# A change to a kernel

A Trainium2 kernel in raw Bass for eight cores. Each change is traced through the code before it is run; then its result is given, and at the end why.

## The inputs

From the reference program:

~~~python
D_MODEL = 1024
BATCH = 16
SEQ = 256
DEPTH = 2
DEC_BATCH = 2
DEC_SEQ = 1024
GRID_W = 64
N_RET_HEADS = 4
RET_DK = 128
RET_DV = 256
RET_CHUNK = 128
N_GMLP_GROUPS = 4
GMLP_CH = 128
GMLP_CHUNK = 128
RET_QK_W = N_RET_HEADS * RET_DK
RET_V_W = N_RET_HEADS * RET_DV
GMLP_W = N_GMLP_GROUPS * GMLP_CH
EVEN_IN_W = 2 * RET_QK_W + 2 * RET_V_W + 2 * GMLP_W
EVEN_OUT_W = RET_V_W + GMLP_W
CONV_CH = D_MODEL
CONV_K = 3
D_FF = 4 * D_MODEL
N_MOD = 6
EPS = 1e-6
def setup_inputs(seed: int = 0) -> dict:
    key = jax.random.key(seed)
    ks = jax.random.split(key, 32)
    nrm = lambda k, shape, s: jax.random.normal(k, shape, jnp.float32) * s
    d = D_MODEL
    inp = {}
    inp["x_prompt"] = nrm(ks[0], (BATCH, SEQ, d), 1.0)
    inp["x_sample"] = nrm(ks[1], (DEC_BATCH, DEC_SEQ, d), 1.0)
    inp["state_l0_ret"] = nrm(ks[2], (DEC_BATCH, 2, N_RET_HEADS, RET_DK, RET_DV), 0.5)
    inp["c"] = nrm(ks[3], (DEC_BATCH, d), 1.0)
    inp["c_ctx"] = nrm(ks[4], (d,), 1.0)
    inp["l0_norm1"] = 1.0 + nrm(ks[5], (d,), 0.1)
    inp["l0_w_in"] = nrm(ks[6], (d, EVEN_IN_W), d ** -0.5)
    inp["l0_ret_decay_exp"] = (5.0 + jnp.arange(N_RET_HEADS, dtype=jnp.float32))[None, :] + nrm(ks[7], (2, N_RET_HEADS), 0.1)
    inp["l0_gmlp_ws"] = nrm(ks[8], (N_GMLP_GROUPS, GMLP_CHUNK, GMLP_CHUNK), GMLP_CHUNK ** -0.5)
    inp["l0_gmlp_b"] = 1.0 + nrm(ks[9], (N_GMLP_GROUPS, GMLP_CHUNK), 0.1)
    inp["l0_w_out"] = nrm(ks[10], (EVEN_OUT_W, d), EVEN_OUT_W ** -0.5)
    inp["l0_norm2"] = 1.0 + nrm(ks[11], (d,), 0.1)
    inp["l0_w_mod"] = nrm(ks[12], (d, N_MOD * d), 0.5 * d ** -0.5)
    inp["l0_b_mod"] = nrm(ks[13], (N_MOD * d,), 0.02)
    inp["l0_ffn_w1"] = nrm(ks[14], (d, D_FF), d ** -0.5)
    inp["l0_ffn_w2"] = nrm(ks[15], (D_FF, d), D_FF ** -0.5)
    inp["l1_norm1"] = 1.0 + nrm(ks[16], (d,), 0.1)
    inp["l1_w_in"] = nrm(ks[17], (d, 3 * CONV_CH), d ** -0.5)
    inp["l1_conv_w"] = nrm(ks[18], (CONV_K, CONV_CH), CONV_K ** -0.5)
    inp["l1_w_out"] = nrm(ks[19], (CONV_CH, d), CONV_CH ** -0.5)
    inp["l1_norm2"] = 1.0 + nrm(ks[20], (d,), 0.1)
    inp["l1_w_mod"] = nrm(ks[21], (d, N_MOD * d), 0.5 * d ** -0.5)
    inp["l1_b_mod"] = nrm(ks[22], (N_MOD * d,), 0.02)
    inp["l1_ffn_w1"] = nrm(ks[23], (d, D_FF), d ** -0.5)
    inp["l1_ffn_w2"] = nrm(ks[24], (D_FF, d), D_FF ** -0.5)
    inp["final_norm"] = 1.0 + nrm(ks[25], (d,), 0.1)
    return inp
~~~

## The kernel

This version passes the check below. Parts that the changes do not touch are left out, as marked.

~~~python
import numpy as np
import concourse.bass as bass
import concourse.mybir as mybir
from concourse.bass_utils import run_bass_kernel_spmd
F32 = mybir.dt.float32
BF16 = mybir.dt.bfloat16
AF = mybir.ActivationFunctionType
OP = mybir.AluOpType
D = 1024
NT = 768
HW = 784
EPS = 1e-6
NSLOT = 8
# ... lines 14 to 18 left out
class Sig:
# ... lines 20 to 24 left out
    def up(self, *key, by=1):
        self.n += by
        self.counts[(self.name,) + key] = self.n
        return self.h, by
    def at(self, *key):
        return self.h, self.counts.get((self.name,) + key, 1)
    def mark(self, *key):
        self.counts[(self.name,) + key] = self.n
# ... lines 33 to 36 left out
    _build(bass.Bass("TRN2", target_bir_lowering=False), counts)
    nc = bass.Bass("TRN2", target_bir_lowering=False)
    _build(nc, counts)
    return nc
# ... lines 41 to 49 stand in the diff
    s += [("in0", 0, IN0[p]) for p in ("q", "k", "u", "v0", "v1", "z", "g0", "g1")]
    s += [("mod",) + MODS_GATE[m] for m in sorted(MODS_GATE)]
    for b in range(4):
        s.append(("out0", 0, b))
        if b in (0, 1):
            s.append(("mod",) + MODS_OUT0[2 * b + 1])
    for l in (0, 1):
        if l == 1:
            placed = 0
            for m in range(8):
                while placed < (3 * m + 2) // 4 + 1:
                    s.append(("in1", 1, placed))
                    placed += 1
                if m in MODS_IN1:
                    s.append(("mod",) + MODS_IN1[m])
            s += [("out1", 1, b) for b in range(2)]
        for b in range(8):
            s.append(("w1", l, b))
            if b in MODS_W1[l]:
                s.append(("mod",) + MODS_W1[l][b])
        for m in range(8):
            s.append(("w2", l, m))
            if l == 0 and m in MODS_W2:
# ... lines 73 to 78 stand in the diff
        return nc.dram_tensor(name, list(shape), F32, kind="ExternalInput").ap()
    xin = din("xin", [128, 8, NT])
    xoth = din("xoth", [3, 128, 8, 256])
    s0 = din("s0", [128, 8, 256])
# ... lines 83 to 92 left out
    for l in (0, 1):
        W[("mod", l)] = din(f"l{l}_w_mod", [12, 128, 4096])
        W[("w1", l)] = din(f"l{l}_ffn_w1", [8, 128, 4096])
        W[("w2", l)] = din(f"l{l}_ffn_w2", [8, 128, 4096])
# ... lines 97 to 100 left out
    y_out = nc.dram_tensor("y", [D, NT], F32, kind="ExternalOutput").ap()
    ns_out = nc.dram_tensor("ns", [2, 2, 4, 128, 256], F32, kind="ExternalOutput").ap()
    pos = {"at": (nc.sbuf_base + 63) // 64 * 64}
    def sb(name, shape, dt=F32):
        size = 4 if dt == F32 else 2
        for n in shape[1:]:
            size *= n
        t = nc.alloc_sbuf_tensor_at(name, list(shape), dt, offset=pos["at"])
        pos["at"] += (size + 31) // 32 * 32
        assert pos["at"] <= 229368, (name, pos["at"])
        return t
    xT = sb("xT", [128, 8, NT])
    hT = sb("hT", [128, 8, HW], BF16)
    ring = [sb(f"ring{i}", [128, 4096], BF16) for i in range(NSLOT)]
    ident = sb("ident", [128, 128])
    ones_bf = sb("ones_bf", [128, 128], BF16)
    vecAT = sb("vecAT", [128, 96])
    vecBT = sb("vecBT", [128, 80])
    scT = sb("scT", [128, 8, 2], BF16)
    mod = [sb(f"mod{l}", [128, 48, 2]) for l in (0, 1)]
    Amod = sb("Amod", [128, 4, 8, 2])
# ... lines 122 to 183 left out
    pos["at"] = base
    aT = sb("aT", [128, 32, NT], BF16)
    rl = sb("rl", [128, 2, NT])
    dg = sb("dg", [128, 24, 128], BF16)
# ... lines 188 to 193 stand in the diff
    mm = Sig(nc, "matmuls_done", counts)
    ac = Sig(nc, "activations_done", counts)
    ve = Sig(nc, "vector_done", counts)
    po = Sig(nc, "power_done", counts)
    slot = [Sig(nc, f"slot{i}_filled", counts) for i in range(NSLOT)]
    ld = {n: Sig(nc, f"{n}_loaded", counts) for n in
          ("ident", "vA", "vB", "tri", "qrow", "rde", "cols", "gws", "gb", "s0", "xo0", "xo1") + tuple(f"x{k}" for k in range(8))}
    st_ns = [Sig(nc, f"state{i}_stored", counts) for i in range(3)]
    st_y = Sig(nc, "y_stored", counts)
    stream, free_order = weight_stream()
    NP = len(stream)
    where = {}
    fill = {}
    for i, key in enumerate(stream):
        s = i if i < NSLOT else where[free_order[i - NSLOT]]
        where[key] = s
        fill[key] = sum(1 for k in stream[:i] if where[k] == s) + 1
    def piece_ready(key):
        return slot[where[key]].h, 16 * fill[key]
    def piece(key):
        nk, cw = SHAPE[key[0]]
        return ring[where[key]][:, 0:nk * cw].rearrange("p (k n) -> p k n", k=nk)
# ... lines 216 to 218 left out
    def wait_phase(e, phase, *sigs):
        for s in sigs:
            if counts.get((s.name, "level", phase), 0):
                e.wait_ge(*s.at("level", phase))
    def sp_program(sp):
        sp.dma_start(out=vecAT[:, :], in_=vecA[:, :]).then_inc(*ld["vA"].up(0, by=16))
# ... lines 225 to 231 left out
        sp.dma_start(out=ident[:, :], in_=ident_d[:, :]).then_inc(*ld["ident"].up(0, by=16))
# ... lines 233 to 245 left out
        for j in range(8):
            sp.wait_ge(*ac.at("S_final", j))
            sp.dma_start(out=ns_out[j // 4, :, j % 4].rearrange("d p e -> p d e"), in_=Sfp[:, j % 3, :, :]).then_inc(*st_ns[j % 3].up(j, by=16))
# ... lines 249 to 254 left out
        for j in (5, 6, 7):
            sp.wait_ge(*st_ns[j % 3].at(j))
    def pool_program(pool):
        def load(i):
            if i == 0:
                for k in range(8):
                    pool.wait_ge(*ld[f"x{k}"].at(0))
# ... lines 262 to 268 stand in the diff
            pool.dma_start(out=ring[where[stream[i]]][:, 0:n], in_=src).then_inc(*slot[where[stream[i]]].up(i, by=16))
        for i in range(17):
            load(i)
            if i == 11:
                pool.dma_start(out=wsT[:, :, :], in_=gws[:, :, :]).then_inc(*ld["gws"].up(0, by=16))
        for t in range(6):
# ... lines 275 to 278 left out
            pool.tensor_tensor(bst[:, r, 11:12], bst[:, r, 10:11], mhalf[:, 0:1], OP.pow).then_inc(*po.up("z_rstd", t))
# ... lines 280 to 283 left out
    def pe_program(pe):
        readers = {b: [] for b in range(8)}
        def claim(b):
            for s in readers[b]:
                pe.wait_ge(*s)
            readers[b] = []
        def group(out, pairs):
            n = len(pairs)
            for i, (l, r) in enumerate(pairs):
                inst = pe.matmul(out, l, r, start=(i == 0), stop=(i == n - 1))
            return inst
        def transposes(items):
            for o, i_, n in items:
                inst = pe.transpose(o, i_, ident[0:n, 0:n])
            return inst
        def stats(n, k):
            if k == 0:
                claim(6)
                claim(7)
# ... lines 303 to 305 left out
            if k == 7:
                readers[6] = [ac.at("ln", n, 0)]
                readers[7] = [ac.at("ln", n, 1)]
        def modulation(l, which, half, b):
            key = ("mod", l, which, half)
            pe.wait_ge(*piece_ready(key))
            claim(b)
            w = piece(key)
            for j in range(4):
                inst = group(PS[b][:, 2 * j:2 * j + 2], [(w[:, k, j * 128:(j + 1) * 128], scT[:, k, :]) for k in range(8)])
            inst.then_inc(*mm.up("piece", key))
# ... lines 317 to 320 left out
        pe.wait_ge(*ac.at("cond"))
        for i, which in enumerate((1, 0)):
# ... lines 323 to 337 left out
        pe.wait_ge(*piece_ready(("in0", 0, IN0["q"])))
        w = piece(("in0", 0, IN0["q"]))
        for k in range(8):
            pe.wait_ge(*ac.at("h", 0, k))
            pe.wait_ge(*ve.at("h", 0, k))
            for m in range(4):
                for gi in (1, 0):
                    a, b_, c = GRPS[gi]
                    inst = pe.matmul(PS[2 * m + gi][:, 0:b_ - a], w[:, k, m * 128:(m + 1) * 128], hT[:, k, a:b_], start=(k == 0), stop=(k == 7))
                    if k == 7:
                        inst.then_inc(*mm.up("q", m, gi))
# ... lines 349 to 352 left out
        def turned(m):
            b = 6 + m % 2
            claim(b)
            if m == 0:
                pe.wait_ge(*ld["ident"].at(0))
            pe.wait_ge(*ac.at("kf", m))
            for t in range(4):
                inst = pe.transpose(PS[b][:, t * 128:(t + 1) * 128], kf[:, m % 2, t * 128:(t + 1) * 128], ident[:, :])
            inst.then_inc(*mm.up("kt", m))
# ... lines 362 to 377 left out
        pe.wait_ge(*piece_ready(("in0", 0, IN0["k"])))
# ... lines 379 to 385 left out
        pe.wait_ge(*piece_ready(("in0", 0, IN0["u"])))
# ... lines 387 to 394 left out
        def other_kv(t):
# ... lines 396 to 404 left out
            for hv in range(2):
                if t == 0:
                    pe.wait_ge(*piece_ready(("in0", 0, IN0[f"v{hv}"])))
# ... lines 408 to 410 left out
        def other_states(t):
# ... lines 412 to 417 left out
            for h in range(4):
                pe.matmul(PS[4 + h][:, 0:256], kso[:, r, 0, h * 128:(h + 1) * 128], vo[:, r, h * 256:(h + 1) * 256],
                          start=(t == 0), stop=(t == 5), skip_group_check=True)
                inst = pe.matmul(PS[4 + h][:, 256:512], kso[:, r, 1, h * 128:(h + 1) * 128], vo[:, r, h * 256:(h + 1) * 256],
                                 start=False, stop=(t == 5), skip_group_check=True)
                if t == 5:
                    inst.then_inc(*mm.up("So", 5, h))
            if t < 5:
                inst.then_inc(*mm.up("So", t))
# ... lines 427 to 438 left out
        def scores(j):
# ... lines 440 to 444 left out
            for jt in range(2):
                inst = pe.matmul(PS[4][:, jt * 256:(jt + 1) * 256], kT[:, h, s * 256 + jt * 128:s * 256 + (jt + 1) * 128],
                                 qT[:, h, s * 256:(s + 1) * 256], start=True, stop=True)
            inst.then_inc(*mm.up("scores", j))
            readers[4] = [ve.at("PT", j)]
        def out_T(j):
# ... lines 451 to 458 left out
            for et in range(2):
# ... lines 460 to 464 left out
                inst = group(PS[b][:, et * 256:(et + 1) * 256], terms)
            inst.then_inc(*mm.up("o", j))
            readers[b] = [ve.at("onorm", j)]
        def final_state(j):
# ... lines 469 to 471 left out
            for d in range(2):
                inst = group(PS[b][:, d * 256:(d + 1) * 256], [(ksc[:, 2 * s + jt, d, h * 128:(h + 1) * 128],
                                                                v_tok[:, 2 * s + jt, h * 256:(h + 1) * 256]) for jt in range(2)])
            inst.then_inc(*mm.up("S_final", j))
# ... lines 476 to 500 left out
        pe.wait_ge(*piece_ready(("in0", 0, IN0["z"])))
# ... lines 502 to 513 left out
        readers[7] = [ac.at("rln", 11)]
        def spatial(t):
            b = 2 + t % 2
            claim(b)
# ... lines 518 to 520 left out
            for g in range(4):
                inst = pe.matmul(PS[b][:, g * 128:(g + 1) * 128], zn[:, t % 2, g * 128:(g + 1) * 128], wsT[:, g, :], start=True, stop=True)
            inst.then_inc(*mm.up("sv", t))
            readers[b] = [ve.at("gm", t)]
# ... lines 525 to 527 left out
        mm.mark("piece", ("in0", 0, IN0["z"]))
        for m in range(8):
            p = f"g{m // 4}"
            if m % 4 == 0:
                pe.wait_ge(*piece_ready(("in0", 0, IN0[p])))
            b = gbank[("g", m)]
            standing(p, ("g", m), m, b)
            for gi in range(2):
                readers[b + gi] = [ve.at("gate", m, gi)]
            if m % 4 == 3:
                mm.mark("piece", ("in0", 0, IN0[p]))
            if m < 3:
                spatial(m + 3)
            if m in MODS_GATE:
                modulation(*MODS_GATE[m], gbank[("mod",) + MODS_GATE[m]])
        phase_end("gate", mm)
        def chunk(key, gi, w, m, rhs, width, ks, first, last):
            b = pbank[key] + gi
            if first:
                claim(b)
            for k in ks:
                inst = pe.matmul(PS[b][:, 0:width], w[:, k, m * 128:(m + 1) * 128], rhs(k), start=(first and k == ks[0]),
                                 stop=(last and k == ks[-1]))
            if last:
                inst.then_inc(*mm.up(*key, gi))
        hA, hB = (lambda k: hT[:, k, 0:512]), (lambda k: hT[:, k, 512:770])
        aA, aB = (lambda k: aT[:, k, 0:512]), (lambda k: aT[:, k, 512:768])
        mA, mB = (lambda k: mixT[:, k, 0:512]), (lambda k: mixT[:, k, 512:768])
        nA, nB = (lambda k: mix1T[:, k, 0:512]), (lambda k: mix1T[:, k, 512:768])
        def from_h(key, w, m, ks, first, last):
# ... lines 558 to 566 stand in the diff
        def first_two(n, keys, ws, ms):
            pe.wait_ge(*ve.at("sh", n))
            pe.wait_ge(*ac.at("h", n, 6, 0))
            for key, w, m in zip(keys, ws, ms):
# ... lines 571 to 576 left out
        pe.wait_ge(*piece_ready(("out0", 0, 0)))
        w = piece(("out0", 0, 0))
        pe.wait_ge(*ve.at("gm", 5))
        pe.wait_ge(*ve.at("mix", 6))
        for mg in range(2):
# ... lines 582 to 584 left out
        for mg in range(2):
            chunk(("out0", mg), 1, w, mg, mB, 256, order[11:], False, True)
            chunk(("out0", mg), 0, w, mg, mA, 512, order[11:], False, True)
        for mg in range(8):
            key = ("out0", mg)
            pk = ("out0", 0, mg // 2)
            if mg >= 2:
                if mg % 2 == 0:
                    pe.wait_ge(*piece_ready(pk))
                chunk(key, 1, piece(pk), mg % 2, mB, 256, order, True, True)
                chunk(key, 0, piece(pk), mg % 2, mA, 512, order, True, True)
            freed(key, lambda gi: ve.at("x", 1, mg, gi))
            if mg % 2 == 1:
                mm.mark("piece", pk)
# ... lines 599 to 604 stand in the diff
            first_two(n, [("w1", l, 0), ("w1", l, 1)], [w, w], [0, 1])
            for m in range(32):
                key = ("w1", l, m)
                pk = ("w1", l, m // 4)
                if m >= 2:
                    if m % 4 == 0:
                        pe.wait_ge(*piece_ready(pk))
                    from_h(key, piece(pk), m % 4, list(range(8)), True, True)
# ... lines 613 to 619 stand in the diff
            pe.wait_ge(*piece_ready(key))
            w = piece(key)
            if mg == 0:
                pe.wait_ge(*ac.at("a", 0, 27))
# ... lines 624 to 632 left out
            mm.mark("piece", key)
            if mg > 0:
                stats(2, mg - 1)
            mod_behind(MODS_W2, mg)
        def conv(m):
            r = m % 2
            pe.wait_ge(*ve.at("xc", m, 0))
            for gi in (1, 0):
                a, b_, c = GRPS[gi]
                b = pbank[("conv", m)] + gi
                nseg, n = SEGS[gi]
                claim(b)
                pe.matmul(PS[b][:, 0:b_ - a], dg[:, 8 + m, :], xc[:, r, a:b_], start=True, stop=False)
                for s in range(nseg):
                    o0 = s * n
                    pe.matmul(PS[b][:, o0 + 1:o0 + n], dg[:, m, :], xc[:, r, a + o0:a + o0 + n - 1], start=False, stop=False)
                    inst = pe.matmul(PS[b][:, o0:o0 + n - 1], dg[:, 16 + m, :], xc[:, r, a + o0 + 1:a + o0 + n], start=False,
                                     stop=(s == nseg - 1))
                inst.then_inc(*mm.up("conv", m, gi))
            freed(("conv", m), lambda gi: ve.at("mix1", m, gi))
        pe.wait_ge(*piece_ready(("in1", 1, 0)))
        w = piece(("in1", 1, 0))
        first_two(2, [("cg", 0), ("hv", 0)], [w, w], [0, 1])
        for m in range(8):
            for j, part in enumerate(("cg", "hv", "bg")):
# ... lines 658 to 660 left out
                if u >= 2:
                    if u % 4 == 0:
                        pe.wait_ge(*piece_ready(pk))
# ... lines 664 to 670 left out
        pe.wait_ge(*piece_ready(("out1", 1, 0)))
        w = piece(("out1", 1, 0))
        pe.wait_ge(*ve.at("mix1", 6, 0))
        for mg in range(2):
# ... lines 675 to 679 left out
        for mg in range(2):
            chunk(("out1", mg), 1, w, mg, nB, 256, [7], False, True)
            chunk(("out1", mg), 0, w, mg, nA, 512, [7], False, True)
        for mg in range(8):
            key = ("out1", mg)
            pk = ("out1", 1, mg // 4)
            if mg == 4:
                pe.wait_ge(*piece_ready(pk))
# ... lines 688 to 705 left out
        for gi in range(2):
            for mg in range(8):
# ... lines 708 to 710 left out
                if gi == 0:
                    pe.wait_ge(*piece_ready(pk))
                w = piece(pk)
                a, b_, c = GRPS[gi]
                for k in range(32):
                    if gi == 0 and mg == 0 and k in (0, 28, 30):
                        pe.wait_ge(*ac.at("a", 1, {0: 27, 28: 29, 30: 31}[k]))
                    inst = pe.matmul(PS[b][:, 0:b_ - a], w[:, k, :], aT[:, k, a:b_], start=(k == 0), stop=(k == 31))
                inst.then_inc(*mm.up("w2", 1, mg, gi))
# ... lines 720 to 725 left out
    def act_program(act):
        act.wait_ge(*ld["vB"].at(0))
        for c in range(2):
            act.activation(scT[:, :, c], vecBT[:, 40 + 8 * c:48 + 8 * c], AF.Silu).then_inc(*ac.up("cond"))
# ... lines 730 to 733 left out
        def inv_rms(n, gi, *ss):
            a, b_, c = GRPS[gi]
            act.wait_ge(*mm.at("ss", n, 7, *ss))
            act.activation(rstd[:, a:b_], PS[6 + gi][:, 0:b_ - a], AF.Ln, scale=1.0 / D, bias=EPS).then_inc(*ac.up("ln", n, gi))
# ... lines 738 to 767 left out
        act.wait_ge(*ve.at("Amod", 0, 0, 1))
        act.wait_ge(*ve.at("mod", 0, 0, 1))
        for k in range(8):
            act.wait_ge(*ve.at("xr", k))
            act.activation(hT[:, k, 0:512], xr[:, k, 0:512], AF.Identity, scale=Amod[:, 0, k, 0:1],
                           bias=mod[0][:, k, 0:1]).then_inc(*ac.up("h", 0, k))
# ... lines 774 to 798 left out
        def other_rms(b, bk):
# ... lines 800 to 805 left out
            act.activation(ro, PS[bk][:, 0:256], AF.Ln, scale=1.0 / D, bias=EPS).then_inc(*ac.up("oln", b))
            act.wait_ge(*ac.at("oln", b))
            act.activation(ro, ro, AF.Exp, scale=-0.5).then_inc(*ac.up("ors", b))
        def other_h(b):
# ... lines 810 to 812 left out
            for k in range(4):
                act.activation(hoN[:, b % 2, k, :], xo[:, b % 2, k, :], AF.Identity, scale=Amod[:, 0, k, 1:2],
                               bias=mod[0][:, k, 1:2]).then_inc(*ac.up("ho", b))
# ... lines 816 to 853 left out
        def state_out(j):
# ... lines 855 to 857 left out
            if j >= 3:
                act.wait_ge(*st_ns[j % 3].at(j - 3))
# ... lines 860 to 900 left out
                act.wait_ge(*mm.at("g", m, gi))
                act.activation(gtmp[:, m % 2, a:b_], PS[b + gi][:, 0:b_ - a], AF.Tanh, scale=0.5).then_inc(*ac.up("tanh", m, gi))
        phase_end("gate", ac)
        def resid(n, l, ni):
# ... lines 905 to 912 stand in the diff
                    a, b_, c = GRPS[gi]
                    act.activation(hT[:, mg, a:b_], xT[:, mg, a:b_], AF.Copy, scale=Amod[:, l * 2 + ni, mg, c:c + 1]
                                   ).then_inc(*ac.up("h", n, mg, gi))
                if mg < 7:
# ... lines 917 to 929 left out
        wait_phase(act, "gate", ve, mm)
        for j in (5, 6, 7):
            act.wait_ge(*st_ns[j % 3].at(j))
# ... lines 933 to 954 left out
    def dve_program(dve):
# ... lines 956 to 958 left out
        for d, sign in ((0, 1.0), (1, -1.0)):
            dve.tensor_scalar(tp[:, d, :], triT[:, :], sign, 0.0, OP.mult, OP.max).then_inc(*ve.up("tri"))
        dve.tensor_scalar(ip[:, 0, :], triT[:, :], 0.0, SDK, OP.is_ge, OP.mult).then_inc(*ve.up("ind"))
        dve.tensor_scalar(ip[:, 1, :], triT[:, :], 0.0, SDK, OP.is_le, OP.mult).then_inc(*ve.up("ind"))
        for k in range(8):
# ... lines 964 to 967 left out
            dve.tensor_tensor(xr[:, k, :], xT[:, k, :], rstd[:, :], OP.mult).then_inc(*ve.up("xr", k))
        dve.wait_ge(*ac.at("kdo"))
        dve.tensor_scalar(kdo[:, :, :], kdo[:, :, :], SDK, None, OP.mult).then_inc(*ve.up("kdo"))
        dve.tensor_scalar(kd[:, :, :], kd[:, :, :], SDK, None, OP.mult).then_inc(*ve.up("kd"))
        dve.wait_ge(*ve.at("ind"))
        for h in range(4):
            dve.wait_ge(*ac.at("decay", h, 1))
            dve.tensor_tensor(dec[:, :, :], dec[:, :, :], ip[:, :, :], OP.mult).then_inc(*ve.up("half", h))
            dve.wait_ge(*ve.at("half", h))
            for jt, x0 in ((0, 128), (1, 0)):
                dve.tensor_tensor(Mm[:, h, jt, :], dec[:, 0, x0:x0 + 256], dec[:, 1, x0:x0 + 256], OP.add).then_inc(*ve.up("mask", h))
        def modulation(l, which, half, b):
            j0 = which * 8 + half * 4
            dve.wait_ge(*mm.at("piece", ("mod", l, which, half)))
# ... lines 982 to 987 stand in the diff
                for c in range(2):
                    dve.scalar_tensor_tensor(Amod[:, l * 2 + ni, 4 * half:4 * half + 4, c], mod[l][:, j0:j0 + 4, c], 1.0,
# ... lines 990 to 997 stand in the diff
            for half in range(2):
                modulation(0, which, half, 2 * i + half)
        dve.wait_ge(*ve.at("mod", 0, 0, 1))
        dve.wait_ge(*ve.at("Amod", 0, 0, 1))
        for k in range(8):
            dve.tensor_scalar(hT[:, k, 512:768], xr[:, k, 512:768], Amod[:, 0, k, 1:2], mod[0][:, k, 1:2], OP.mult, OP.add
                              ).then_inc(*ve.up("h", 0, k))
        dve.wait_ge(*ac.at("qdec"))
        for m in range(4):
            dve.wait_ge(*mm.at("q", m, 1))
            dve.tensor_copy(qT[:, m, 512:768], PS[2 * m + 1][:, 0:256]).then_inc(*ve.up("qTB", m))
            for d in range(2):
                dve.tensor_tensor(qdT[:, d, m, :], PS[2 * m + 1][:, 0:256], qdec[:, d, m, :], OP.mult).then_inc(*ve.up("qdT", m))
# ... lines 1011 to 1013 left out
        def k_turned(m):
            dve.wait_ge(*ac.at("ksc", m))
            src = PS[6 + m % 2][:, :].rearrange("p (s j n) -> p j s n", s=2, j=2)
            for jt in range(2):
                dve.tensor_scalar(ksc[:, :, 0, m * 128:(m + 1) * 128].rearrange("p (s j) n -> p j s n", j=2)[:, jt], src[:, jt],
                                  kd[:, jt, m:m + 1], None, OP.mult).then_inc(*ve.up("ksc", m))
        def other_norm(b):
            ro = rstd[:, b % 2 * 256:(b % 2 + 1) * 256]
            dve.wait_ge(*ac.at("ors", b))
            dve.tensor_tensor(xo[:, b % 2, :, :], xo[:, b % 2, :, :], ro.unsqueeze(1).broadcast_to([128, 8, 256]), OP.mult
# ... lines 1024 to 1027 left out
            for k in range(4, 8):
                dve.tensor_scalar(hoN[:, b % 2, k, :], xo[:, b % 2, k, :], Amod[:, 0, k, 1:2], mod[0][:, k, 1:2], OP.mult, OP.add
                                  ).then_inc(*ve.up("ho", b))
        def other_k(t):
# ... lines 1032 to 1034 left out
            for d in range(2):
                dve.tensor_tensor(kso[:, t % 2, d, :].rearrange("p (h n) -> p h n", h=4),
                                  PS[obank[("ko", t)]][:, :].rearrange("p (h n) -> p h n", h=4),
                                  kdo[:, t, 4 * d:4 * d + 4].unsqueeze(2).broadcast_to([128, 4, 128]), OP.mult).then_inc(*ve.up("kso", t))
# ... lines 1039 to 1049 left out
        for j in range(8):
            dve.tensor_scalar(SinF[:, j, :], SinF[:, j, :], c0B[:, j:j + 1], None, OP.mult).then_inc(*ve.up("SinF0"))
# ... lines 1052 to 1063 left out
        def o_out(j):
# ... lines 1065 to 1067 left out
            dve.tensor_tensor(onorm[:, 2 * h:2 * h + 2, s * 256:(s + 1) * 256], PS[(3, 5, 6)[j % 3]][:, :].rearrange("p (e n) -> p e n", e=2),
                              ro.unsqueeze(1).broadcast_to([128, 2, 256]), OP.mult).then_inc(*ve.up("onorm", j))
# ... lines 1070 to 1083 left out
        def z_stats(t):
# ... lines 1085 to 1092 left out
            dve.tensor_scalar(bst[:, r, 10:11], bst[:, r, 9:10], EPS, None, OP.add).then_inc(*ve.up("z_var", t))
        def z_norm(t):
# ... lines 1095 to 1098 left out
            dve.tensor_scalar(zn[:, r, :], zg[:, r, :], bst[:, r, 8:9], bst[:, r, 11:12], OP.subtract, OP.mult).then_inc(*ve.up("zn", t))
        def gm_out(t):
# ... lines 1101 to 1104 left out
            dve.tensor_tensor(gmt[:, :, :], PS[2 + t % 2][:, :].rearrange("p (g n) -> p g n", g=4), gbB[:, :, :], OP.add
                              ).then_inc(*ve.up("gmt", t))
            dve.wait_ge(*ve.at("gmt", t))
            dve.tensor_tensor(mixT[:, 8:12, t * 128:(t + 1) * 128], gmt[:, :, :], uT[:, :, t * 128:(t + 1) * 128], OP.mult
                              ).then_inc(*ve.up("gm", t))
            counts[("vector_done", "gm", t)] = ve.n
        def gate(m):
            b = gbank[("g", m)]
            for gi in (1, 0):
                a, b_, c = GRPS[gi]
                dve.wait_ge(*ac.at("tanh", m, gi))
                dve.scalar_tensor_tensor(gtmp[:, m % 2, a:b_], gtmp[:, m % 2, a:b_], 1.0, PS[b + gi][:, 0:b_ - a], OP.add, OP.mult
                                         ).then_inc(*ve.up("gate", m, gi))
            dve.wait_ge(*ve.at("gate", m, 0))
            dve.tensor_tensor(mixT[:, m, :], gtmp[:, m % 2, :], onorm[:, m, :], OP.mult).then_inc(*ve.up("mix", m))
# ... lines 1120 to 1134 left out
        for m in range(8):
            if m < 3:
                gm_out(m + 3)
            gate(m)
            if m in MODS_GATE:
# ... lines 1140 to 1145 stand in the diff
                    dve.wait_ge(*mm.at(*key, mg, gi))
                    if mg == 0:
                        dve.wait_ge(*ve.at("mod", l, which, 1))
                    dve.scalar_tensor_tensor(xT[:, mg, a:b_], PS[pbank[key + (mg,)] + gi][:, 0:b_ - a],
# ... lines 1150 to 1155 stand in the diff
                if n == 2:
                    for j in range(3 * mg, 3 * mg + 3):
                        dve.tensor_scalar(dg[:, j, :], ident[:, :], vecBT[:, 56 + j:57 + j], None, OP.mult).then_inc(*ve.up("dg"))
        def scaled(n, key, out, bias, *sig):
            for gi in (1, 0):
                a, b_, c = GRPS[gi]
                b = pbank[key] + gi
# ... lines 1163 to 1165 left out
                dve.wait_ge(*ac.at("rstd", n, gi))
                dve.tensor_tensor(out[:, a:b_], PS[b][:, 0:b_ - a], rstd[:, a:b_], OP.mult).then_inc(*ve.up(*sig, gi))
        def mlp_up(l, n):
            for m in range(32):
# ... lines 1170 to 1181 stand in the diff
            for gi in (1, 0):
                a, b_, c = GRPS[gi]
                dve.wait_ge(*mm.at("conv", m, gi))
                dve.wait_ge(*ve.at("bg", m, gi))
                dve.scalar_tensor_tensor(mix1T[:, m, a:b_], tb[:, m % 2, a:b_], wbias[1][:, 3 * m + 2, c:c + 1],
                                         PS[pbank[("conv", m)] + gi][:, 0:b_ - a], OP.add, OP.mult).then_inc(*ve.up("mix1", m, gi))
        for m in range(8):
# ... lines 1189 to 1196 left out
            for gi in (1, 0):
# ... lines 1198 to 1200 left out
                dve.scalar_tensor_tensor(xc[:, m % 2, a:b_], tq[2][:, a:b_], wbias[1][:, 3 * m + 1, c:c + 1], cS[:, m % 2, a:b_],
                                         OP.add, OP.mult).then_inc(*ve.up("xc", m, gi))
            scaled(2, ("bg", m), tb[:, m % 2, :], wbias[1][:, 3 * m + 2, :], "bg", m)
            mod_behind(MODS_IN1, m)
# ... lines 1205 to 1207 left out
        def norm_out(k, gi):
# ... lines 1209 to 1212 left out
            dve.scalar_tensor_tensor(xT[:, k, a:b_], xT[:, k, a:b_], vecBT[:, 32 + k:33 + k], rstd[:, a:b_], OP.mult, OP.mult
                                     ).then_inc(*ve.up("y", k, gi))
        for gi in range(2):
            a, b_, c = GRPS[gi]
            for mg in range(8):
                dve.wait_ge(*mm.at("w2", 1, mg, gi))
                if mg == 0:
                    dve.wait_ge(*ve.at("mod", 1, 5, 1))
                dve.scalar_tensor_tensor(xT[:, mg, a:b_], PS[(8 * gi + mg) % 6][:, 0:b_ - a], mod[1][:, 40 + mg, c:c + 1],
                                         xT[:, mg, a:b_], OP.mult, OP.add).then_inc(*ve.up("x", 4, mg, gi))
# ... lines 1223 to 1227 left out
    obank, vbank, gbank, pbank = {}, {}, {}, {}
    turns = []
    for t in range(6):
        turns += [("ko", t), ("vo", t, 0), ("vo", t, 1)]
        if t == 1:
            turns.append(("osum", 2))
    for i, key in enumerate(turns):
        obank[key] = i % 4
    turns = []
    for i in range(12):
        turns.append(("v", i))
        if i >= 5:
            turns.append(("St", i - 5))
    turns += [("z", 0), ("St", 7), ("z", 1), ("z", 3), ("z", 4), ("z", 5)]
    for i, key in enumerate(turns):
# ... lines 1243 to 1245 left out
    for m in range(8):
        turns.append(("g", m))
        if m in MODS_GATE:
            turns.append(("mod",) + MODS_GATE[m])
    for i, key in enumerate(turns):
        gbank[key] = (4, 6, 0)[i % 3]
    pairs = []
    for mg in range(8):
# ... lines 1254 to 1259 stand in the diff
                pairs.append(("cg", m))
                if m > 0:
                    pairs.append(("conv", m - 1))
                pairs += [("hv", m), ("bg", m)]
                if m in MODS_IN1:
                    pairs.append(("mod",) + MODS_IN1[m])
# ... lines 1266 to 1277 stand in the diff
    sp_program(nc.sync)
    pool_program(nc.gpsimd)
    pe_program(nc.tensor)
    act_program(nc.scalar)
    dve_program(nc.vector)
_CACHE = {}
def _tiles(w, cw):
    K, N = w.shape
    return np.ascontiguousarray(w.reshape(K // 128, 128, N // cw, cw).transpose(2, 1, 0, 3)).reshape(N // cw, 128, -1)
def kernel(**inp):
# ... lines 1288 to 1293 left out
    ident = np.eye(128, dtype=np.float32)
    vecA = np.ascontiguousarray(np.concatenate([f("l0_b_mod").reshape(48, 128), f("l1_b_mod").reshape(48, 128)], 0).T)
# ... lines 1296 to 1298 left out
    qrow = np.ascontiguousarray(np.broadcast_to(np.stack([i + 1, 256 - i])[None], (128, 2, 256)))
    gb = np.ascontiguousarray(np.broadcast_to(f("l0_gmlp_b")[None], (128, 4, 128)))
    rde = np.ascontiguousarray(np.broadcast_to(f("l0_ret_decay_exp").reshape(1, 8), (128, 8)))
    shared = {
        "vecA": vecA, "tri": tri, "qrow": qrow, "gb": gb, "rde": rde, "ident_d": ident,
        "gws": np.ascontiguousarray(f("l0_gmlp_ws").transpose(2, 0, 1)),
        "l0_w_in": _tiles(f("l0_w_in"), 512), "l0_w_out": _tiles(f("l0_w_out"), 256), "l1_w_out": _tiles(f("l1_w_out"), 512),
# ... lines 1306 to 1312 stand in the diff
    pos = np.arange(128, dtype=np.float32)
    for core in range(8):
        b, q = core // 4, core % 4
        own = slice(256 * q, 256 * q + 256)
        xin = np.concatenate([x_prompt[2 * core], x_prompt[2 * core + 1], x_sample[b, own]], 0)
        oth_idx = np.concatenate([np.arange(0, 256 * q), np.arange(256 * q + 256, 1024)])
        xoth = x_sample[b, oth_idx]
        vecB = np.concatenate([
            f("l0_norm1").reshape(8, 128), f("l0_norm2").reshape(8, 128), f("l1_norm1").reshape(8, 128),
            f("l1_norm2").reshape(8, 128), f("final_norm").reshape(8, 128), c_ctx.reshape(8, 128), c[b].reshape(8, 128),
            f("l1_conv_w").reshape(24, 128)], 0)
# ... lines 1324 to 1329 left out
        T = oth_idx.astype(np.float32).reshape(6, 128)
        tstart, tend = 256 * q, 256 * q + 255
        BIG = np.float32(1e6)
        for t in range(6):
            ef = np.where(T[t] < tstart, tstart - 1 - T[t], BIG)
            eb = np.where(T[t] > tend, T[t] - tend - 1, BIG)
            cols[:, 6 + 2 * t] = ef
            cols[:, 7 + 2 * t] = eb
        m = dict(shared)
        m.update({"xin": np.ascontiguousarray(xin.T.reshape(8, 128, NT).transpose(1, 0, 2)),
                  "xoth": np.ascontiguousarray(xoth.T.reshape(8, 128, 3, 256).transpose(2, 1, 0, 3)),
                  "s0": np.ascontiguousarray(state[b].reshape(8, 128, 256).transpose(1, 0, 2)),
                  "vecB": np.ascontiguousarray(vecB.T), "cols": cols})
        in_maps.append(m)
    res = run_bass_kernel_spmd(nc, in_maps, core_ids=list(range(8)))
    y_prompt = np.zeros((16, 256, D), np.float32)
    y_sample = np.zeros((2, 1024, D), np.float32)
    new_state = np.zeros((16, 2, 4, 128, 256), np.float32)
    for core in range(8):
        r = res.results[core]
        b, q = core // 4, core % 4
        y = np.asarray(r["y"]).T
# ... lines 1352 to 1356 left out
~~~

## The check

Each version is built for the chip and then run in the instruction-level simulator with its race detector on. The run must end, and the outputs must be finite and agree with the reference within bounds. A version can fail by a data race, a semaphore race, a deadlock, NaN or inf, wrong values, a read of memory that it has not written, or a refusal by the build. The simulator fills memory that was never written with NaN and refuses most reads of bytes that still belong to an earlier tile.

## Change 1, to the kernel above

~~~diff
--- before.py
+++ after.py
@@ -41,9 +41,12 @@
 IN0 = {"q": 0, "k": 1, "v0": 2, "v1": 3, "g0": 4, "g1": 5, "u": 6, "z": 7}
 MODS_GATE = {1: (0, 2, 0), 3: (0, 2, 1), 5: (0, 4, 0), 7: (0, 4, 1)}
 MODS_OUT0 = {1: (0, 3, 0), 3: (0, 3, 1)}
-MODS_W1 = ({1: (0, 5, 0), 2: (0, 5, 1), 4: (1, 1, 0), 6: (1, 1, 1)}, {2: (1, 5, 0), 4: (1, 5, 1)})
-MODS_W2 = {1: (1, 0, 0), 2: (1, 0, 1), 4: (1, 2, 0), 6: (1, 2, 1)}
+MODS_W1 = ({0: (0, 5, 0), 3: (0, 5, 1), 6: (1, 1, 0)}, {0: (1, 5, 0), 3: (1, 5, 1)})
+MODS_W2 = {0: (1, 1, 1), 1: (1, 0, 0), 2: (1, 0, 1), 4: (1, 2, 0), 6: (1, 2, 1)}
 MODS_IN1 = {1: (1, 4, 0), 3: (1, 4, 1), 4: (1, 3, 0), 6: (1, 3, 1)}
+MOD_ROWS = {(0, 5), (1, 1), (1, 0), (1, 5)}
+BEHIND = {("mod", 0, 5, 0): ("w1", 0, 2), ("mod", 0, 5, 1): ("w1", 0, 6), ("mod", 1, 1, 0): ("w1", 0, 7), ("mod", 1, 1, 1): ("w2", 0, 1),
+          ("mod", 1, 0, 0): ("w2", 0, 2), ("mod", 1, 0, 1): ("w2", 0, 3), ("mod", 1, 5, 0): ("w1", 1, 2), ("mod", 1, 5, 1): ("w1", 1, 6)}
 SHAPE = {"mod": (8, 512), "in0": (8, 512), "out0": (12, 256), "w1": (8, 512), "w2": (32, 128), "in1": (8, 512), "out1": (8, 512)}
 def weight_stream():
     s = [("mod", 0, 1, 0), ("mod", 0, 1, 1), ("mod", 0, 0, 0), ("mod", 0, 0, 1)]
@@ -73,6 +76,9 @@
                 s.append(("mod",) + MODS_W2[m])
     free = s[0:4] + [("in0", 0, IN0[p]) for p in ("q", "u", "k", "v0", "v1", "z")]
     free += [s[12], ("in0", 0, IN0["g0"]), s[13], s[14], ("in0", 0, IN0["g1"]), s[15]] + s[16:]
+    for key in BEHIND:
+        free.remove(key)
+        free.insert(free.index(BEHIND[key]) + 1, key)
     return s, free
 def _build(nc, counts):
     def din(name, shape):
@@ -188,6 +194,10 @@
     cS = sb("cS", [128, 2, NT])
     xc = sb("xc", [128, 2, NT], BF16)
     tb = sb("tb", [128, 2, NT])
+    scB = sb("scB", [128, 2, D], BF16)
+    prod = sb("prod", [128, 2, D], BF16)
+    identb = sb("identb", [128, 128], BF16)
+    macc = sb("macc", [128, 2, 4, 2])
     pos["at"] = base
     mix1T = sb("mix1T", [128, 8, NT], BF16)
     PS = [nc.alloc_psum_tensor(f"ps{i}", [128, 512], F32) for i in range(8)]
@@ -262,7 +272,8 @@
             if i >= INFLIGHT:
                 pool.wait_ge(*piece_ready(stream[i - INFLIGHT]))
             if i >= NSLOT:
-                pool.wait_ge(*mm.at("piece", free_order[i - NSLOT]))
+                old = free_order[i - NSLOT]
+                pool.wait_ge(*(ve if old[0] == "mod" and old[1:3] in MOD_ROWS else mm).at("piece", old))
             kind, l, *rest = stream[i]
             src = W[(kind, l)][2 * rest[0] + rest[1] if kind == "mod" else rest[0]]
             n = SHAPE[kind][0] * SHAPE[kind][1]
@@ -558,9 +569,21 @@
             chunk(key, 1, w, m, hB, 258, ks, first, last)
             chunk(key, 0, w, m, hA, 512, ks, first, last)
         def mod_behind(table, at):
-            if at in table:
+            if at in table and table[at][:2] not in MOD_ROWS:
                 key = ("mod",) + table[at]
                 modulation(*table[at], pbank[key])
+        def conditions(c):
+            b = pbank[("cond", c)]
+            if c == 0:
+                pe.wait_ge(*ve.at("identb"))
+            for k in range(8):
+                if k % 4 == 0:
+                    claim(b + k // 4)
+                inst = pe.matmul(PS[b + k // 4][:, k % 4 * 128:(k % 4 + 1) * 128], scT[:, k, c:c + 1].broadcast_to([128, 128]), identb[:, :],
+                                 start=True, stop=True)
+            inst.then_inc(*mm.up("cond_row", c))
+            for h in range(2):
+                readers[b + h] = [ve.at("cond_row", c)]
         def freed(key, *what):
             for gi in range(2):
                 readers[pbank[key] + gi] = [s(gi) for s in what]
@@ -599,6 +622,8 @@
             if mg > 0:
                 stats(1, mg - 1)
             mod_behind(MODS_OUT0, mg)
+            if mg in (5, 6):
+                conditions(mg - 5)
         def mlp_up(l, n):
             pe.wait_ge(*piece_ready(("w1", l, 0)))
             w = piece(("w1", l, 0))
@@ -613,7 +638,6 @@
                 freed(key, lambda gi: ve.at("t", l, m, gi))
                 if m % 4 == 3:
                     mm.mark("piece", pk)
-                    mod_behind(MODS_W1[l], m // 4)
         mlp_up(0, 1)
         for mg in range(8):
             key = ("w2", 0, mg)
@@ -905,8 +929,8 @@
             for mg in range(8):
                 act.wait_ge(*ve.at("x", n, mg, 0))
                 act.wait_ge(*ve.at("x", n, mg, 1))
-                if mg == 0:
-                    act.wait_ge(*ve.at("Amod", l, ni, 1))
+                if mg % 4 == 0:
+                    act.wait_ge(*ve.at("Amod", l, ni, mg // 4))
                 if mg == 7:
                     square(n, mg)
                 for gi in (1, 0):
@@ -982,6 +1006,33 @@
             for c in range(2):
                 dve.tensor_tensor(mod[l][:, j0:j0 + 4, c], PS[b][:, 0:8].rearrange("p (j c) -> p j c", c=2)[:, :, c],
                                   vecAT[:, l * 48 + j0:l * 48 + j0 + 4], OP.add).then_inc(*ve.up("mod", l, which, half))
+            scales(l, which, half)
+        done = []
+        def mod_rows(l, which, half, steps):
+            key = ("mod", l, which, half)
+            j0 = which * 8 + half * 4
+            w = ring[where[key]][:, :].rearrange("p (j n) -> p j n", j=4)
+            r = half
+            if steps[0] == 0:
+                dve.wait_ge(*piece_ready(key))
+            for i in steps:
+                j, c = i // 2, i % 2
+                if i >= 2:
+                    dve.wait_ge(*ve.at("mod_step", key, i - 2))
+                elif done:
+                    dve.wait_ge(*ve.at("mod_step", done[-1], 6 + i))
+                dve.scalar_tensor_tensor(prod[:, c, :], w[:, j, :], 1.0, scB[:, c, :], OP.mult, OP.mult, accum_out=macc[:, r, j, c:c + 1]
+                                         ).then_inc(*ve.up("mod_step", key, i))
+            if steps[-1] == 7:
+                done.append(key)
+                ve.mark("piece", key)
+                dve.wait_ge(*ve.at("piece", key))
+                for c in range(2):
+                    dve.tensor_tensor(mod[l][:, j0:j0 + 4, c], macc[:, r, :, c], vecAT[:, l * 48 + j0:l * 48 + j0 + 4], OP.add
+                                      ).then_inc(*ve.up("mod", l, which, half))
+                scales(l, which, half)
+        def scales(l, which, half):
+            j0 = which * 8 + half * 4
             if which in (1, 4):
                 ni = 0 if which == 1 else 1
                 dve.wait_ge(*ve.at("mod", l, which, half))
@@ -990,8 +1041,13 @@
                                              vecBT[:, (l * 2 + ni) * 8 + 4 * half:(l * 2 + ni) * 8 + 4 * half + 4], OP.add, OP.mult
                                              ).then_inc(*ve.up("Amod", l, ni, half))
         def mod_behind(table, at):
-            if at in table:
+            if at in table and table[at][:2] not in MOD_ROWS:
                 modulation(*table[at], pbank[("mod",) + table[at]])
+        def conditions(c):
+            b = pbank[("cond", c)]
+            dve.wait_ge(*mm.at("cond_row", c))
+            for h in range(2):
+                dve.tensor_copy(scB[:, c, h * 512:(h + 1) * 512], PS[b + h][:, :]).then_inc(*ve.up("cond_row", c))
         dve.wait_ge(*ld["vA"].at(0))
         dve.wait_ge(*ld["vB"].at(0))
         for i, which in enumerate((1, 0)):
@@ -1140,6 +1196,11 @@
                 modulation(*MODS_GATE[m], gbank[("mod",) + MODS_GATE[m]])
         phase_end("gate", ve)
         def resid(n, l, which, key, table, sh_l, sh_which):
+            if n == 1:
+                dve.tensor_copy(identb[:, :], ident[:, :]).then_inc(*ve.up("identb"))
+            if n == 2:
+                dve.wait_ge(*ve.at("cond_row", 1))
+                mod_rows(1, 1, 0, range(8))
             for mg in range(8):
                 for gi in (1, 0):
                     a, b_, c = GRPS[gi]
@@ -1150,6 +1211,22 @@
                                              mod[l][:, which * 8 + mg, c:c + 1], xT[:, mg, a:b_], OP.mult, OP.add
                                              ).then_inc(*ve.up("x", n, mg, gi))
                 mod_behind(table, mg)
+                if n == 1 and mg == 4:
+                    wait_phase(dve, "gate", ac, mm)
+                    for j in (5, 6, 7):
+                        dve.wait_ge(*st_ns[j % 3].at(j))
+                if n == 1 and mg in (5, 6):
+                    conditions(mg - 5)
+                if n == 2 and mg == 0:
+                    mod_rows(1, 1, 1, range(6))
+                if n == 2 and mg == 1:
+                    mod_rows(1, 1, 1, range(6, 8))
+                    mod_rows(1, 0, 0, range(4))
+                if n == 2 and mg == 2:
+                    mod_rows(1, 0, 0, range(4, 8))
+                    mod_rows(1, 0, 1, range(2))
+                if n == 2 and mg == 3:
+                    mod_rows(1, 0, 1, range(2, 8))
                 if mg == 6:
                     dve.wait_ge(*ve.at("mod", sh_l, sh_which, 1))
                     dve.tensor_copy(hT[:, :, 768:770], mod[sh_l][:, sh_which * 8:sh_which * 8 + 8, :]).then_inc(*ve.up("sh", n))
@@ -1170,12 +1247,11 @@
                 if m >= 3:
                     dve.wait_ge(*ac.at("relu", l, m - 3, 0))
                 scaled(n, ("w1", l, m), tq[m % 3], wbias[2 * l][:, m, :], "t", l, m)
-                if m % 4 == 3:
-                    mod_behind(MODS_W1[l], m // 4)
+                if m == 0:
+                    dve.wait_ge(*ve.at("cond_row", 1))
+                if m % 2 == 1:
+                    mod_rows(l, 5, m // 16, [m // 2 % 8])
         resid(1, 0, 2, ("out0",), MODS_OUT0, 0, 3)
-        wait_phase(dve, "gate", ac, mm)
-        for j in (5, 6, 7):
-            dve.wait_ge(*st_ns[j % 3].at(j))
         mlp_up(0, 1)
         resid(2, 0, 5, ("w2", 0), MODS_W2, 1, 0)
         def mixed(m):
@@ -1254,6 +1330,8 @@
         pairs.append(("out0", mg))
         if mg in MODS_OUT0:
             pairs.append(("mod",) + MODS_OUT0[mg])
+        if mg in (5, 6):
+            pairs.append(("cond", mg - 5))
     for l in (0, 1):
         if l == 1:
             for m in range(8):
@@ -1266,12 +1344,10 @@
             pairs += [("out1", 0), ("conv", 7)] + [("out1", mg) for mg in range(1, 8)]
         for m in range(32):
             pairs.append(("w1", l, m))
-            if m % 4 == 3 and m // 4 in MODS_W1[l]:
-                pairs.append(("mod",) + MODS_W1[l][m // 4])
         if l == 0:
             for mg in range(8):
                 pairs.append(("w2", 0, mg))
-                if mg in MODS_W2:
+                if mg in MODS_W2 and MODS_W2[mg][:2] not in MOD_ROWS:
                     pairs.append(("mod",) + MODS_W2[mg])
     for i, key in enumerate(pairs):
         pbank[key] = 2 * (i % 3)
@@ -1306,7 +1382,14 @@
         "l1_w_in": _tiles(f("l1_w_in").reshape(D, 3, 8, 128)[:, [1, 2, 0]].transpose(0, 2, 1, 3).reshape(D, 3 * D), 512),
     }
     for l in (0, 1):
-        shared[f"l{l}_w_mod"] = _tiles(f(f"l{l}_w_mod"), 512)
+        w = f(f"l{l}_w_mod")
+        t = _tiles(w, 512)
+        for l_, which in MOD_ROWS:
+            if l_ == l:
+                for half in range(2):
+                    n0 = which * 1024 + half * 512
+                    t[2 * which + half] = w[:, n0:n0 + 512].T.reshape(4, 128, D).transpose(1, 0, 2).reshape(128, 4 * D)
+        shared[f"l{l}_w_mod"] = t
         shared[f"l{l}_ffn_w1"] = _tiles(f(f"l{l}_ffn_w1"), 512)
         shared[f"l{l}_ffn_w2"] = _tiles(f(f"l{l}_ffn_w2"), 128)
     in_maps = []
~~~

### Trace

1. The hunks in order.
- Tables: `MODS_W1` and `MODS_W2` rearranged; `MOD_ROWS` and `BEHIND` added.
- `weight_stream`: eight mod keys move in the free order.
- SBUF: `scB`, `prod`, `identb`, `macc` after `tb`.
- Pool: eight keys wait on `ve` instead of `mm`.
- PE: `mod_behind` skips rows; `conditions(c)` added after out0 mg 5 and 6; the call in `mlp_up` removed.
- ACT `resid`: waits `Amod` per half.
- DVE: `scales` split out; `mod_rows` and `conditions` added; calls in `resid` and `mlp_up`; the gate wait moves to mg 4.
- Banks: `cond` pairs in, row mods out.
- Host: row mod tiles transposed.

2. Is each row key produced and consumed once? The stream holds (0,5,0), (0,5,1), (1,1,0) in w1 of layer 0, (1,1,1), (1,0,0), (1,0,1) in w2, and (1,5,0), (1,5,1) in w1 of layer 1. DVE runs (0,5) and (1,5) through `mod_rows(l, 5, m // 16, [m // 2 % 8])`: m=1 gives half 0 step 0, m=15 step 7, m=17 half 1 step 0, m=31 step 7. `resid` n=2 runs the other four to step 7. All eight are in `BEHIND`. Closed.

3. Can the ring deadlock? Let x be the stream index of w1 0 0. Stream: x w1 0, +1 mod050, +2..+4 w1 1-3, +5 mod051, +6..+8 w1 4-6, +9 mod110, +10 w1 7, +11 w2 0, +12 mod111, +13 w2 1, +14 mod100, +15 w2 2, +16 mod101, +17 w2 3, +18 w2 4, +19 mod120, +20 w2 5, +21 w2 6, +22 mod121, +23 w2 7.
Free: x w1 0, +1 w1 1, +2 w1 2, +3 mod050, +4..+7 w1 3-6, +8 mod051, +9 w1 7, +10 mod110, +11 w2 0, +12 w2 1, +13 mod111, +14 w2 2, +15 mod100, +16 w2 3, +17 mod101.
Load i waits on free i-8. mod050 is released at DVE m=15, needing w1 3 (+4), and gates +11. mod051 is released at m=31, needing w1 7 (+10), and gates +16. mod110 is released before any x add of `resid` 2 and gates w2 4. mod111 needs x(2,0) and gates w2 6. mod100, released after x(2,2), gates w2 7. mod101 gates +25.
Layer 1: mod150 gates +11 and mod151 gates +16 (w2 6), while w1 7 is at +9. Every release needs only earlier loads. No cycle.

4. Is the slot released too early? `ve.mark("piece", key)` after step 7 records `ve.n`, so `ve` at that value covers all eight reads. Pool tests `old[1:3] in MOD_ROWS`, for instance (1,1). DVE waits `piece_ready(key)` when `steps[0] == 0`, which holds for every first call. Closed.

5. DVE hazards: the Trainium skill warns that a same-engine read after write is stale without a semaphore. `prod[:, c, :]` from step i follows a wait on step i-2; steps 0 and 1 wait on steps 6 and 7 of `done[-1]`. `macc` is read after `dve.wait_ge(*ve.at("piece", key))`. Rewriting `macc[:, 0]` by (1,0,0) comes after a wait on (1,1,1) step 6, which lies behind the (1,1,0) adds. `scales` waits on `mod` first. Closed.

6. Is the arithmetic right? The host tile puts `w[k, n0 + 128j + p]` at partition p, column 1024j + k. The condition matmul gives out[m, n] = sum over p of scT[p,k,c]·I[p,n] = scT[n,k,c], in every row m, at column 128k + n. That is feature 128k + n, matching the tile. `macc[p, half, j, c]` is then the wanted sum, and `vecAT` adds the bias at j0 + j. scT is bf16, so PSUM to `scB` loses nothing. This needs `accum_out` to hold the sum along the free dimension; the Trainium skill names accumulator outputs and does not give their operator for this instruction, so that stays a residual doubt.

7. Operands. The step-0 stationary operand has column step 0, inside the range the Trainium skill gives for fast weight loading. `prod` is bf16 but `macc` is F32, so the accumulator is written in full precision. Both SBUF inputs of the vector op start at partition 0, so the different-quadrant hang does not arise.

8. PSUM. Pairs: out0 0, out0 1, mod, out0 2, out0 3, mod, out0 4, out0 5 (index 7), cond0 (8), out0 6 (9), cond1 (10), out0 7 (11), w1 0 (12). cond0 has banks 4 and 5, out0 6 banks 0 and 1, cond1 banks 2 and 3, out0 7 banks 4 and 5. out0 7 claims after `ve.at("cond_row", 0)`, whose final count covers both copies. Each `start=True` clears the bank's bits, but the columns are disjoint and nothing accumulates. DVE waits `mm.at("cond_row", c)`, put on the last matmul. On DVE cond0 comes after x(1,5), and PE reaches cond0 after out0 5 and stats(1,4), which need only x(1,4). No circular wait.

9. First reads. `identb` is copied from `ident`; DVE has by then waited on gate-phase matmuls that follow PE's wait on `ld["ident"]`. PE waits `ve.at("identb")`. `mlp_up` and `resid` 2 wait `cond_row` 1 before reading `scB`. The later overlay `mix1T` covers 12288 bytes from base, inside `aT` (49152), so `scB` survives into layer 1.

10. Does an early write land on live phase-0 bytes? `identb` is written before the moved gate wait. By then DVE has waited on tanh(7,0) and on the matmul of mod (0,4,1), the last printed PE work before `phase_end("gate", mm)`; the SP stores 5, 6 and 7 of `Sfp` are not covered by that. `scB` is written after the gate and `st_ns` waits, but while out0 7 may still read `mixT`. The offsets of `Sfp` and `mixT` are in lines left out. The printed lines show no overlap, so no fault follows.

11. Space. From base: aT 49152, rl 6144, dg 6144, cS 6144, xc 3072, tb 6144, plus 8512 new. The hidden tensors keep the total from being formed.

12. ACT: `Amod` halves are waited at mg 0 and 4. For n=2, half 0 is ready before x(2,0) and half 1 after mg 1. `sh` at mg 6 needs mod(1,0,1), finished at mg 3. The x add at mg 0 needs mod(0,5,1), done at m=31. Closed.

13. Weighing: no step leads to a failure. The riskiest new access is the DVE read of ring slots, now released through `ve`; it closes by `ve.mark("piece", key)` after step 7. The early writes of `identb` and `scB` over unseen offsets, the space of step 11, and the accumulator operator, are the remaining doubts. The forecast is a pass.

Verdict before the run: it passes the check (chance of passing: 70 in 100).

### Result

The version passed the check. It also gave the right result on a Trainium2 chip.

## Why change 1 passed

A near version failed with a data race:

~~~text
RaceCondition: Single-core race (core 0)
WRITE(prod_117) without proper synchronization with prior op WRITE(prod_117) which is DVE instruction #246, but this WRITE is only synchronized with DVE instructions through #242.
[cut]
~~~

From that version to this one (the hunks that bear on the fault; 2 others are left out):

~~~diff
--- before.py
+++ after.py
@@ -197,5 +196,5 @@
     tb = sb("tb", [128, 2, NT])
     scB = sb("scB", [128, 2, D], BF16)
-    prod = sb("prod", [128, D], BF16)
+    prod = sb("prod", [128, 2, D], BF16)
     identb = sb("identb", [128, 128], BF16)
     macc = sb("macc", [128, 2, 4, 2])
@@ -1009,4 +1008,5 @@
                                   vecAT[:, l * 48 + j0:l * 48 + j0 + 4], OP.add).then_inc(*ve.up("mod", l, which, half))
             scales(l, which, half)
+        done = []
         def mod_rows(l, which, half, steps):
             key = ("mod", l, which, half)
@@ -1018,7 +1018,13 @@
             for i in steps:
                 j, c = i // 2, i % 2
-                dve.scalar_tensor_tensor(prod[:, :], w[:, j, :], 1.0, scB[:, c, :], OP.mult, OP.mult, accum_out=macc[:, r, j, c:c + 1]
-                                         ).then_inc(*ve.up("piece", key))
+                if i >= 2:
+                    dve.wait_ge(*ve.at("mod_step", key, i - 2))
+                elif done:
+                    dve.wait_ge(*ve.at("mod_step", done[-1], 6 + i))
+                dve.scalar_tensor_tensor(prod[:, c, :], w[:, j, :], 1.0, scB[:, c, :], OP.mult, OP.mult, accum_out=macc[:, r, j, c:c + 1]
+                                         ).then_inc(*ve.up("mod_step", key, i))
             if steps[-1] == 7:
+                done.append(key)
+                ve.mark("piece", key)
                 dve.wait_ge(*ve.at("piece", key))
                 for c in range(2):
~~~

The weak place is `prod`, a scratch output that every step of `mod_rows` overwrites. DVE issues steps 0 to 7 in order, but issue order does not order two DVE writes for the race detector.

The near version had one buffer, `prod[:, :]`, and no wait between steps. Its message names the pair's memory: a WRITE of `prod_117` against the WRITE by DVE instruction #246, with synchronisation only through #242. Which step of which key #246 is, the message does not say.

This version splits `prod` by `c` and gives each step its own count, `ve.up("mod_step", key, i)`. Step i then waits on step i-2, the last writer of the same half. Steps 0 and 1 wait on steps 6 and 7 of `done[-1]`, the key finished before. That chain holds across the split calls, because keys run one after another and `done` is appended only after step 7. The first key has no earlier writer.

The deciding rule comes from the message: on DVE a rewrite must be synchronised with the prior write, even though one engine makes both. The Trainium skill is close: it measures stale same-engine read-after-write on DVE without a semaphore, but not this write-after-write. `ve.mark("piece", key)` then keeps the Pool release at the count after step 7.

The trace in hindsight. Step 5 decided it: it followed the `prod` halves through the wait on step i-2 and on `done[-1]`, the lines the near version lacked. Recounted, step 3's stream and free offsets and step 8's banks hold.
False in step 3: "mod111 needs x(2,0)" stops short. Steps 6 and 7 of that key run at `mg == 1`, after x(2,1), so its release also needs w2 1 at +13; that is still ahead of the +21 it gates, so the conclusion of no cycle holds.
Step 9 holds: `mix1T` is the only SBUF allocation printed after `scB` that starts again from `base`, and it ends inside `aT`.
Step 13 names the ring release as riskiest; the failure nearby was in `prod`.
Steps 10 and 11 rested on left-out offsets. The pass settles, for the simulator, the accumulator operator of step 6, the overlaps of step 10 and the space of step 11; the correct run on the chip bears out the operator there too.

To carry over. When a vector operation with an accumulator output is repeated over one scratch buffer, check that each rewrite waits on the semaphore count of the last write to the same bytes, including the first steps of the next group.
